# A change to a kernel

A Trainium2 kernel in Tile. Each change is traced through the code before it is run; then its result is given, and at the end why.

## The inputs

From the reference program:

~~~python
D_MODEL = 1024
BATCH = 1
SEQ = 512
DEPTH = 2
CHUNK = 64
Q_BLOCK = 128
EPS = 1e-6
ROPE_THETA = 10000.0
SB_HEAD_DIM = 64
SB_WIDTH = D_MODEL // 2
SB_HEADS = SB_WIDTH // SB_HEAD_DIM
DF_HEAD_DIM = 64
DF_WIDTH = D_MODEL - SB_WIDTH
DF_HEADS = DF_WIDTH // (2 * DF_HEAD_DIM)
MIX_WIDTH = SB_WIDTH + DF_WIDTH
PROJ_WIDTH = 3 * SB_WIDTH + 3 * DF_WIDTH
D_FF = 4 * D_MODEL
kernel_name = "hybrid_stickbreak_diffattn_sqrelu"
_drawn_inputs = setup_inputs
def setup_inputs(seed: int = 0) -> dict:
    key = jax.random.key(seed)
    ks = jax.random.split(key, 14)
    f32 = jnp.float32
    out_scale = (2.0 * DEPTH) ** -0.5
    x = jax.random.normal(ks[0], (BATCH, SEQ, D_MODEL), f32)
    w_in = jax.random.normal(ks[1], (DEPTH, D_MODEL, PROJ_WIDTH), f32) * D_MODEL ** -0.5
    w_o = jax.random.normal(ks[2], (DEPTH, MIX_WIDTH, D_MODEL), f32) * (MIX_WIDTH ** -0.5) * out_scale
    attn_norm = 1.0 + 0.02 * jax.random.normal(ks[3], (DEPTH, D_MODEL), f32)
    subln_norm = 1.0 + 0.02 * jax.random.normal(ks[4], (DEPTH, 2 * DF_HEAD_DIM), f32)
    lam_q1 = 0.1 * jax.random.normal(ks[5], (DEPTH, DF_HEAD_DIM), f32)
    lam_k1 = 0.1 * jax.random.normal(ks[6], (DEPTH, DF_HEAD_DIM), f32)
    lam_q2 = 0.1 * jax.random.normal(ks[7], (DEPTH, DF_HEAD_DIM), f32)
    lam_k2 = 0.1 * jax.random.normal(ks[8], (DEPTH, DF_HEAD_DIM), f32)
    mlp_norm = 1.0 + 0.02 * jax.random.normal(ks[9], (DEPTH, D_MODEL), f32)
    w_ff1 = jax.random.normal(ks[10], (DEPTH, D_MODEL, D_FF), f32) * D_MODEL ** -0.5
    w_ff2 = jax.random.normal(ks[11], (DEPTH, D_FF, D_MODEL), f32) * (D_FF ** -0.5) * out_scale
    final_norm = 1.0 + 0.02 * jax.random.normal(ks[12], (D_MODEL,), f32)
    return {"x": x, "w_in": w_in, "w_o": w_o, "attn_norm": attn_norm,
            "subln_norm": subln_norm, "lam_q1": lam_q1, "lam_k1": lam_k1,
            "lam_q2": lam_q2, "lam_k2": lam_k2, "mlp_norm": mlp_norm,
            "w_ff1": w_ff1, "w_ff2": w_ff2, "final_norm": final_norm}
def setup_inputs(seed=0):
    import zlib
    import numpy as np
    out = dict(_drawn_inputs(seed))
    spreads = {}
    factors = {'attn_norm': 4.3, 'subln_norm': 8.0, 'mlp_norm': 3.566, 'final_norm': 2.888}
    for name, (base, spread) in spreads.items():
        noise = np.random.default_rng([zlib.crc32(name.encode()), seed]).standard_normal(out[name].shape)
        drawn = base * np.exp(spread * noise) if base else spread * noise
        out[name] = __import__('jax').numpy.asarray(drawn.astype(out[name].dtype))
    for name, factor in factors.items():
        out[name] = (out[name] * factor).astype(out[name].dtype)
    return out
~~~

## The kernel

This version passes the check below. Parts that the changes do not touch are left out, as marked.

~~~python
import math
from contextlib import ExitStack
import concourse.bass as bass
import concourse.tile as tile
from concourse import mybir
from concourse.masks import make_identity
from concourse._compat import with_exitstack
F32 = mybir.dt.float32
F32R = mybir.dt.float32r
BF16 = mybir.dt.bfloat16
AF = mybir.ActivationFunctionType
ALU = mybir.AluOpType
AX = mybir.AxisListType
PSUM = bass.MemoryType.PSUM
P = 128
S = 512
D = 1024
L = 2
FF = 4096
KC = D // P
FC = FF // P
GROUPS = 4
GP = FC // GROUPS // 2
EPS = 1e-6
SCALE = 0.125
NEG = -1.0e30
MMC = 0.000422
ORDER = ("d0", "w0", "d1", "w1", "d2", "w2", "d3", "w3", "s0", "u0", "s1", "u1", "s2", "u2", "s3", "u3")
LAG2, LAG3, KSB = 2, 3, 7
MTB = 1
TB = 5
RST = 2
WARM = 10
RA, RB, DLY_V = (21, 20), (32, 31), 3.5
MAN = ()
_CTX = {}
DLY_R, DLY_D, DLY_S = 3.5, 8.0, 6.0
TAIL, ATT, DENSE, CAP = 6.0, 54.0, 145.0, 0.1
FORMS = ("11", "x3", "x2", "22", "x1", "21", "x4")
SIDE = {"11": 0, "x4": 1, "21": 2, "x3": 3, "x1": 4, "x2": 5, "22": 6}
HOME = {"11": 0, "x1": 0, "x3": 1, "x2": 1, "x4": 1, "22": 2, "21": 2}
CAME = (4, 5, 6, 7, 0, 1, 2, 3)
QUADS = ("11", "12", "22", "21")
SBQ, SBK, SBV, DFQ, DFK, DFV = (i * 512 for i in range(6))
def _unit_list():
    units = []
    def qk(l, cq, ck, b):
        units.append(("p", l, cq + b * P))
        units.append(("p", l, ck + b * P))
# ... lines 50 to 69 left out
_UNITS = _unit_list()
_RING = [i for i, u in enumerate(_UNITS) if u[0] != "f"]
_SLOT = {u: n for n, u in enumerate(_RING)}
_QUAD = [(l, g, q, c) for l in range(L) for g in range(GROUPS) for c in range(GP // 2) for q in QUADS]
class _Weights:
    def __init__(self, nc, dram, rawp, splp):
        self.nc, self.dram, self.rawp = nc, dram, rawp
        self.loaded = self.split = self.used = self.turn = 0
        self.raw, self.tiles, self.home, self.then = {}, {}, {}, {}
        self.depth = 3
        self.pools = [splp]
        self.owner = {}
    def load(self, n):
        while self.loaded < min(n, len(_RING)):
            i = _RING[self.loaded]
            t = self.rawp.tile([P, 1024], F32, tag="raw", name=f"raw{i}")
            self.nc.sync.dma_start(t, self.dram[self.loaded])
            self.raw[i] = t
            self.loaded += 1
    def split_part(self, i, a, b):
# ... lines 90 to 92 left out
        if i not in self.tiles:
# ... lines 94 to 96 left out
            hi = self.pools[k // 2].tile([P, 1024], F32R, tag="whi", name=f"whi{i}")
            lo = self.pools[k // 2].tile([P, 1024], F32R, tag="wlo", name=f"wlo{i}")
# ... lines 99 to 102 left out
        self.last = h, nc.vector.tensor_tensor(
            out=lo[:, a:b], in0=raw[:, a:b], in1=hi[:, a:b].bitcast(F32), op=ALU.subtract)
    def spot(self, i):
        n = 2 * len(self.pools) if _UNITS[i][0] in "1f" else 2
        return self.turn % n if self.turn < n else 0
    def do_split(self, n, ahead=None):
        while self.split < min(n, len(_UNITS)):
            i = self.split
# ... lines 111 to 122 left out
            for fn in self.then.pop(i, ()):
                fn()
    def next(self, kind, alone=False):
        i = self.used
        assert _UNITS[i][0] in kind
        self.used += 1
        if i > 0 and not alone:
            self.do_split(i + 2 * len(self.pools), i)
        return self.tiles.pop(i)
@with_exitstack
def trunk(ctx, tc, xT, w, w2, gains, gfin, lamv, cos, sin, out):
    nc = tc.nc
    cp = ctx.enter_context(tc.tile_pool(name="cp", bufs=1))
    wraw = ctx.enter_context(tc.tile_pool(name="wraw", bufs=3))
    wspl = ctx.enter_context(tc.tile_pool(name="wspl", bufs=2))
    ps = ctx.enter_context(tc.tile_pool(name="ps", bufs=2, space=PSUM))
    banks = {"t": 2, "mm": 2, "s": 3, "o": 1}
    turn = [0]
    def bank(tag, name):
        if tag == "any":
            tag = ("mm", "s", "s", "mm", "s")[turn[0] % 5]
            turn[0] += 1
        return ps.tile([P, 512], F32, tag=tag, name=name, bufs=banks[tag])
    if MAN:
        ctx.enter_context(tc.manual_schedule(engines={getattr(mybir.EngineType, e) for e in MAN}))
    W = _Weights(nc, w, wraw, wspl)
    cp.tile([P, 96], F32, tag="lead", name="lead")
    x = cp.tile([P, KC, S], F32, tag="x", name="x")
    h_hi = cp.tile([P, KC, S], F32R, tag="h_hi", name="h_hi")
    h_lo = cp.tile([P, KC, S], F32R, tag="h_lo", name="h_lo")
    ssq = cp.tile([P, S], F32, tag="ssq", name="ssq")
    rbc = cp.tile([P, S], F32, tag="rbc", name="rbc")
    cos_t = cp.tile([P, S], F32, tag="cos", name="cos_t")
    sin_t = cp.tile([P, S], F32, tag="sin", name="sin_t")
    edge = cp.tile([P, S], F32, tag="edge", name="edge")
    ident = edge[:, 384:512]
    lam_sm = cp.tile([P, L, 2], F32, tag="lamsm", name="lam_sm")
    lam_ex = cp.tile([P, L, 2], F32, tag="lamex", name="lam_ex")
    g_all = cp.tile([P, 42], F32, tag="g", name="g_all")
    nc.scalar.dma_start(g_all, gains)
    raws = [wraw.tile([P, 1024], F32, tag="raw", name=f"raw{i}") for i in range(2)]
# ... lines 164 to 172 left out
    ones = cp.tile([P, 1], F32, tag="ones", name="ones")
    nc.vector.memset(ones, 1.0)
    mhalf = cp.tile([P, 4], F32, tag="mhalf", name="mhalf")
    nc.vector.memset(mhalf, -0.5)
    nc.gpsimd.memset(edge[:, 0:384], 0.0)
    prime = cp.tile([P, 1], F32, tag="prime", name="prime")
# ... lines 179 to 183 left out
    def gcol(which, l, c):
        i = {"attn": l * 8, "mlp": 16 + l * 8, "final": 32, "sub": 40 + l}[which] + c
        return g_all[:, i : i + 1]
    nlam = cp.tile([P, L], F32, tag="nlam", name="nlam")
    gsub = cp.tile([P, L], F32, tag="gsub", name="gsub")
    rcol = cp.tile([P, 4], F32, tag="rcol", name="rcol")
    ms = cp.tile([P, 4], F32, tag="ms", name="ms")
    chi = cp.tile([P, 4], F32R, tag="chi", name="chi")
    clo = cp.tile([P, 4], F32, tag="clo", name="clo")
    ones_r = cp.tile([P, 1], F32R, tag="onesr", name="ones_r")
    nc.vector.memset(ones_r.bitcast(F32), 1.0)
    fin = cp.tile([P, 24], F32, tag="fin", name="fin")
    cp.tile([P, 88], F32, tag="trail", name="trail")
    def split(hi, lo, src):
        nc.scalar.activation(hi, src, AF.Copy)
        nc.vector.tensor_tensor(out=lo, in0=src, in1=hi.bitcast(F32), op=ALU.subtract)
    def make_h(c, g):
        a = nc.scalar.activation(h_hi[:, c, :], x[:, c, :], AF.Copy, scale=g)
        return a, nc.vector.scalar_tensor_tensor(
            out=h_lo[:, c, :], in0=x[:, c, :], scalar=g, in1=h_hi[:, c, :].bitcast(F32),
            op0=ALU.mult, op1=ALU.subtract)
    def add_sq(c, first, sqt, eng=nc.gpsimd):
        if first:
            return nc.scalar.activation(ssq, x[:, c, :], AF.Square), None
        sq = sqt("sq")
        s = nc.scalar.activation(sq, x[:, c, :], AF.Square)
        return s, eng.tensor_tensor(out=ssq, in0=ssq, in1=sq, op=ALU.add)
    def behind(a, b):
        tc.add_manual_dep(a.ins, b.ins.name, mybir.DependencyInfo(
            mybir.DependencyClass.NoSync, mybir.DependencyReason.DATA), reason="order")
    def rms_a(src, inv_n, col, name, eng, dgt, floor=None):
        pt = bank("t", "rs_" + name)
        if RST and eng is not nc.gpsimd or RST == 2:
            for j in range(4):
                nc.tensor.transpose(pt[:, j * P : (j + 1) * P], src[:, j * P : (j + 1) * P], ident)
            nc.vector.tensor_reduce(out=ms, in_=pt.rearrange("p (j f) -> p j f", j=4), axis=AX.X, op=ALU.add)
            if floor is None:
                nc.vector.tensor_scalar(out=ms, in0=ms, scalar1=inv_n, scalar2=EPS, op0=ALU.mult, op1=ALU.add)
            else:
                nc.vector.scalar_tensor_tensor(
                    out=ms, in0=ms, scalar=inv_n, in1=floor, op0=ALU.mult, op1=ALU.add)
        else:
            for j in range(4):
                nc.tensor.matmul(pt[:, j : j + 1], src[:, j * P : (j + 1) * P], ones, start=True, stop=True)
            nc.vector.tensor_scalar(out=ms, in0=pt[:, 0:4], scalar1=inv_n, scalar2=EPS, op0=ALU.mult, op1=ALU.add)
        nc.gpsimd.tensor_tensor(out=col, in0=ms, in1=mhalf, op=ALU.pow)
        nc.vector.tensor_copy(chi, col)
        nc.vector.tensor_sub(clo, col, chi.bitcast(F32))
        dg_hi, dg_lo = dgt("dgh" + name), dgt("dgl" + name)
        idb = ident.unsqueeze(1).to_broadcast([P, 4, P])
        eng.tensor_mul(
            dg_hi.rearrange("p (j t) -> p j t", j=4), idb, chi.bitcast(F32).unsqueeze(2).to_broadcast([P, 4, P]))
        eng.tensor_mul(
            dg_lo.rearrange("p (j t) -> p j t", j=4), idb, clo.unsqueeze(2).to_broadcast([P, 4, P]))
        return dg_hi, dg_lo
    def rms_b(bc, name, dg, tag="t"):
        dg_hi, dg_lo = dg
        pb = bank(tag, "rb_" + name)
        nc.tensor.matmul(pb, ones_r.to_broadcast([P, P]), dg_hi, start=True, stop=False)
        nc.tensor.matmul(pb, ones_r.to_broadcast([P, P]), dg_lo, start=False, stop=True)
        nc.scalar.copy(bc, pb)
    def three(pt, a, b, first, last):
        ah, al = a
        bh, bl = b
        nc.tensor.matmul(pt, ah, bh, start=first, stop=False)
        nc.tensor.matmul(pt, ah, bl, start=False, stop=False)
        nc.tensor.matmul(pt, al, bh, start=False, stop=last)
    def hpair(c):
        return h_hi[:, c, :], h_lo[:, c, :]
    def wpair(u, c, n=P):
        return u[0][:, c * n : (c + 1) * n], u[1][:, c * n : (c + 1) * n]
    def block(name, tag="mm"):
        pt = bank(tag, name)
        u = W.next("px" if name[0] == "p" else "1")
        for c in range(KC):
            three(pt, wpair(u, c), hpair(c), c == 0, c == KC - 1)
            yield pt if c == KC - 1 else None
    def constants(a2):
        nc.sync.dma_start(cos_t, cos)
        nc.sync.dma_start(sin_t, sin)
        lam_in = a2.tile([P, L * 4 * 64], F32, tag="t", name="lam_in", bufs=TB)
        nc.sync.dma_start(lam_in, lamv.partition_broadcast(P))
        lam4 = lam_in.rearrange("p (l j d) -> p l j d", l=L, j=4)
        lam_pr = a2.tile([P, L, 2, 128], F32, tag="t", name="lam_pr", bufs=TB)[:, :, :, 0:64]
        for l in range(L):
            for m in range(2):
                nc.vector.tensor_mul(lam_pr[:, l, m, :], lam4[:, l, 2 * m, :], lam4[:, l, 2 * m + 1, :])
                nc.vector.tensor_reduce(out=lam_sm[:, l, m : m + 1], in_=lam_pr[:, l, m, :], axis=AX.X, op=ALU.add)
        nc.scalar.activation(lam_ex.rearrange("p l m -> p (l m)"), lam_sm.rearrange("p l m -> p (l m)"), AF.Exp)
        for l in range(L):
# ... lines 274 to 278 left out
    for l in range(L):
        with ExitStack() as actx:
            ap_ = actx.enter_context(tc.tile_pool(name=f"at{l}", bufs=1))
            a2 = actx.enter_context(tc.tile_pool(name=f"a2{l}", bufs=2))
            a3 = actx.enter_context(tc.tile_pool(name=f"a3{l}", bufs=2))
            md_hi = ap_.tile([P, 4, S], F32R, tag="mdh", name=f"mdh{l}")
            md_lo = ap_.tile([P, 4, S], F32R, tag="mdl", name=f"mdl{l}")
            vs = ap_.tile([P, 4, 8, P], F32R, tag="vs", name=f"vs{l}")
            vd_hi = ap_.tile([P, 4, 512], F32R, tag="vdh", name=f"vdh{l}")
            vd_lo = ap_.tile([P, 4, 512], F32R, tag="vdl", name=f"vdl{l}")
            ms_hi, ms_lo = vd_hi, vd_lo
            zt = []
            for i in range(2):
                zh = ap_.tile([P, 512], F32R, tag=f"zh{i}", name=f"zh{l}_{i}")
                zl = ap_.tile([P, 512], F32R, tag=f"zl{i}", name=f"zl{l}_{i}")
                nc.gpsimd.memset(zh[:, 0:128].bitcast(F32), 0.0)
                nc.gpsimd.memset(zl[:, 0:128].bitcast(F32), 0.0)
                zt.append((zh, zl))
            zn = [0]
            def tt(name):
                return a2.tile([P, S], F32, tag="t", name=name, bufs=TB)
            def tr(name):
                return a2.tile([P, S], F32R, tag="dg", name=name)
            def parts(name):
                return a2.tile([P, 2, 2, S], F32R, tag="hl", name=name)
# ... lines 304 to 310 left out
            else:
                pts, opened = opened_by.pop()
            first = W.split
            for i in range(2):
                W.home[first + i] = tuple(
                    m[:, 2 * i : 2 * i + 2, :].rearrange("p e t -> p (e t)") for m in (md_hi, md_lo))
            if l:
                W.do_split(first + 1)
                opened = W.last
            came = CAME if l else range(KC)
            squares = [add_sq(c, n == 0, tt, nc.vector) for n, c in enumerate(came)]
            behind(squares[0][0], opened[0])
            behind(squares[1][1], opened[1])
            for a, b in zip(squares[1:], squares):
                behind(a[0], b[0])
            W.do_split(first + 1)
            if l == 0:
                behind(squares[2][0], W.last[0])
                behind(squares[2][1], W.last[1])
            W.do_split(first + 2)
            if l:
                behind(squares[4][0], W.last[0])
                behind(squares[4][1], W.last[1])
            else:
                constants(a2)
            def evict_v(pt, kind, b, which):
                t = tt(f"tv{l}{kind}{b}")
                nc.vector.tensor_mul(t, pt, rbc)
                def rest():
                    tv = bank("s" if kind == "u" else "t", f"vT{l}{kind}{b}")
                    for tb in range(4):
                        nc.tensor.transpose(tv[:, tb * P : (tb + 1) * P], t[:, tb * P : (tb + 1) * P], ident)
                    if kind == "u":
                        hi, lo = (vs[:, :, 2 * b : 2 * b + 2, a : a + 64] for a in (0, 64))
                        src = tv.rearrange("p (t h e) -> p t h e", t=4, h=2)
                    else:
                        hi, lo = (v[:, :, b * P : (b + 1) * P] for v in (vd_hi, vd_lo))
                        src = tv.rearrange("p (t e) -> p t e", t=4)
                    nc.scalar.activation(hi, src, AF.Copy)
                    nc.vector.tensor_tensor(out=lo, in0=src, in1=hi.bitcast(F32), op=ALU.subtract)
                    ready[("vs" if kind == "u" else "vd", b)] = clock[0] + 1.5
# ... lines 352 to 358 left out
            def defer(delay, fn):
                later.append((clock[0] + delay, fn))
                later.sort(key=lambda e: e[0])
            def stack_tiles(kind, b, which):
                nm = f"{l}{kind}{b}{which}"
                out = [a2.tile([P, 2, S], F32R, tag="st" + which, name="st" + nm)]
                if which == "k":
                    out.append(a2.tile([P, 2, S], F32R, tag="kl", name="kl" + nm))
                stacks[(kind, b, which)] = out
                return out
            def move(dst, src):
                nc.sync.dma_start(dst.bitcast(F32), src.bitcast(F32))
            def evict_s(pt, kind, b, which):
                nm = f"{l}{kind}{b}{which}"
# ... lines 373 to 387 left out
                if which == "k":
                    ready[(kind, b)] = clock[0] + DLY_S
            def evict_d(pt, kind, b, which):
                nm = f"{l}{kind}{b}{which}"
                u, v = tt("u" + nm), tt("v" + nm)
                nc.vector.tensor_mul(u, pt, cos_t)
                nc.vector.tensor_mul(v, pt, sin_t)
                if which == "q":
                    heads[("x", b)] = (u, v)
                    return
                u1, v1 = heads.pop(("x", b))
                def rest():
                    nc.gpsimd.tensor_sub(u1, u1, v)
                    nc.gpsimd.tensor_add(v1, v1, u)
                    q, = stack_tiles(kind, b, "q")
                    k = stack_tiles(kind, b, "k")
                    hl = parts("hl" + nm)
                    for j, o in enumerate((u1, v1)):
                        split(hl[:, 0, j, :], hl[:, 1, j, :], o)
                        to = slice(64 * j, 64 * j + 64)
                        for m in range(2):
                            rq = slice(32 * m, 32 * m + 32)
                            rk = slice(64 + 32 * m, 64 + 32 * m + 32)
                            move(q[to, m, :], hl[rq, :, j, :])
                            for half in range(2):
                                move(k[half][to, m, :], hl[rk, half, j, :].unsqueeze(1).to_broadcast([32, 2, S]))
                    ready[(kind, b)] = clock[0] + DLY_D
                defer(DLY_R, rest)
            def scores(pt, st, m, i):
                wd = P * (i + 1)
                wp = max(wd, 256)
                q = st["q"][0]
                k, kl = st["k"]
                qs = slice(i * P, (i + 1) * P)
                nc.tensor.matmul(pt[:, 0:wp], q[:, m, qs], k[:, m, 0:wp], start=True, stop=False)
                nc.tensor.matmul(pt[:, 0:wp], q[:, m, qs], kl[:, m, 0:wp], start=False, stop=True)
            def s1_sb(u):
                b, m, half = u["b"], u["m"], u["half"]
                st = {w: stacks[("s", b, w)] for w in "qk"}
                u["w"] = []
                for i in (2 * half, 2 * half + 1):
# ... lines 429 to 432 left out
                    keep = a2.tile([P, S], F32, tag="ks", name="keep" + nm, bufs=KSB)
                    sig = a2.tile([P, S], F32, tag="ks", name="sig" + nm, bufs=KSB)
                    C = a3.tile([P, S + 1], F32, tag="C", name="C" + nm)
                    nc.scalar.activation(keep[:, 0:wd], pt[:, 0:wd], AF.Sigmoid, scale=-1.0)
                    ends["sig"] = nc.scalar.activation(sig[:, 0:wd], pt[:, 0:wd], AF.Sigmoid)
                    nc.gpsimd.memset(C[:, wd : wd + 1], 0.0)
                    nc.vector.tensor_tensor_scan(
                        out=C[:, 0:wd][:, ::-1], data0=keep[:, 0:wd][:, ::-1], data1=edge[:, S - wd : S][:, ::-1],
                        initial=0.0, op0=ALU.mult, op1=ALU.add)
                    nc.gpsimd.tensor_mul(sig[:, 0:wd], sig[:, 0:wd], C[:, 1 : wd + 1])
                    u["w"].append(sig)
                    yield max(wd, 256) * 2 * MMC
            def s1_df(u):
# ... lines 446 to 448 left out
                if half == 0:
                    tops[b] = a3.tile([P, 4], F32, tag="top", name=f"top{l}{b}", bufs=3)
                top = tops[b]
                for i in (2 * half, 2 * half + 1):
                    wd = P * (i + 1)
                    nm = f"{l}d{b}{i}"
                    sm = a3.tile([P, 5], F32, tag="sm", name="sm" + nm, bufs=4)
                    sums = (top[:, i : i + 1], sm[:, 2:3])
                    pr = []
                    both = bank("s", f"S{nm}") if wd <= 256 else None
                    for m in range(2):
                        pt = bank("s", f"S{nm}{m}") if both is None else both[:, 256 * m : 256 * m + 256]
                        scores(pt, st, m, i)
                        p = a2.tile([P, S], F32, tag="ks", name=f"p{nm}{m}", bufs=KSB)
                        if both is None:
                            nc.vector.memset(pt[0:64, wd - 64 : wd], NEG)
                            nc.vector.tensor_reduce(
                                out=sm[:, m : m + 1], in_=pt[:, 0:wd], axis=AX.X, op=ALU.max, negate=True)
                        elif m == 1:
                            nc.vector.memset(both.rearrange("p (m k) -> p m k", m=2)[0:64, :, wd - 64 : wd], NEG)
                            nc.vector.tensor_reduce(
                                out=sm[:, 0:2], in_=both.rearrange("p (m k) -> p m k", m=2)[:, :, 0:wd],
                                axis=AX.X, op=ALU.max, negate=True)
                        pr.append((p, pt))
                        if both is None or m == 1:
                            for mm, (pp, ss) in enumerate(pr):
                                if both is None and mm < m:
                                    continue
                                ends["exp"] = nc.scalar.activation(
                                    pp[:, 0:wd], ss[:, 0:wd], AF.Exp, bias=sm[:, mm : mm + 1],
                                    accum_out=sums[mm])
                        if m == 0 and both is None:
                            yield max(wd, 256) * 2 * MMC
                    pr = [pp for pp, _ in pr]
# ... lines 483 to 486 left out
                    nc.vector.scalar_tensor_tensor(
                        out=pr[0][:, 0:wd], in0=pr[1][:, 0:wd], scalar=sm[:, 4:5], in1=pr[0][:, 0:wd],
                        op0=ALU.mult, op1=ALU.add)
                    u["w"].append(pr[0])
                    yield max(wd, 256) * (2 if both is None else 4) * MMC
            def table(fn, last):
                a = nc.scalar.activation(prime, mhalf[:, 0:1], fn)
                behind(a, last)
            def s2(u):
                half = u["half"]
                nm = f"{l}{u['kind']}{u['b']}{u['m']}{half}"
                u["wT"] = {}
                for bk in range(half + 1):
# ... lines 500 to 512 left out
                    else:
                        zh = a2.tile([P, 512], F32R, tag="fh", name="fh" + nm, bufs=1)
                        zl = a2.tile([P, 512], F32R, tag="fl", name="fl" + nm, bufs=1)
# ... lines 516 to 523 left out
            def s3(u):
# ... lines 525 to 530 left out
                for kb in range(n):
                    wh, wl = u["wT"][kb]
                    if kind == "s":
                        v = vs[:, kb, 2 * b + m, :]
                        nc.tensor.matmul(o, v, wh, start=(kb == 0), stop=False)
                        nc.tensor.matmul(o, v, wl, start=False, stop=(kb == n - 1))
                    else:
                        three(o, (vd_hi[:, kb, b * P : (b + 1) * P], vd_lo[:, kb, b * P : (b + 1) * P]), (wh, wl),
                              kb == 0, kb == n - 1)
                    if kb % 2 and kb < n - 1:
                        yield 2 * 256 * (2 if kind == "s" else 3) * MMC
                if half == 1:
                    o = heads.pop(key)
                    if kind == "s":
                        if m == 0:
                            heads[("mt", b)] = a2.tile([P, S], F32, tag="mt", name=f"mt{l}{b}", bufs=MTB)
                        mt = heads[("mt", b)]
                        oc = tt(f"oc{l}{b}{m}")[0:64, :]
                        nc.scalar.copy(oc, o[64:128, :])
                        nc.vector.tensor_add(mt[64 * m : 64 * m + 64, :], o[0:64, :], oc)
                        if m == 1:
                            split(ms_hi[:, b, :], ms_lo[:, b, :], mt)
                    else:
                        os_ = a2.tile([P, S], F32, tag="mt", name=f"os{l}{b}", bufs=MTB)
# ... lines 555 to 557 left out
                        rc = a3.tile([P, 4], F32, tag="rc", name=f"rc{l}{b}")
# ... lines 559 to 570 left out
            def ok(key):
                return ready.get(key, 1e9) <= clock[0]
            late = []
            def start_norm():
                b, os_, sqo, rc = late[0]
                floor = a3.tile([P, 4], F32, tag="floor", name=f"floor{l}{b}")
                nc.vector.scalar_tensor_tensor(
                    out=floor, in0=tops[b], scalar=EPS, in1=tops[b], op0=ALU.mult, op1=ALU.mult)
                dgs[b] = rms_a(sqo, 1.0 / P, rc, f"d{l}{b}", nc.gpsimd, tr, floor)
                return 0.43
            def finish():
                b, os_, _, _ = late.pop(0)
                rb = tt(f"rb{l}{b}")
                rms_b(rb, f"d{l}{b}", dgs[b], "s")
                nc.gpsimd.tensor_mul(os_, os_, rb)
                split(md_hi[:, b, :], md_lo[:, b, :], os_)
                return 0.43
            def behind_scores(i, stage):
                n = len(units)
                if stage == 1:
                    yield start_norm()
                if 0 <= i - LAG2 < n:
                    yield from s2(units[i - LAG2])
                if stage == 2:
                    yield finish()
                if 0 <= i - LAG3 < n:
                    while not ok(("v" + units[i - LAG3]["kind"], units[i - LAG3]["b"])):
                        yield 0
                    yield from s3(units[i - LAG3])
            def attn():
                n = len(units)
                stage = 0
                for i in range(n + LAG3):
                    stage = stage + 1 if late else 0
                    rest = behind_scores(i, stage)
                    if i < n:
# ... lines 607 to 610 left out
                        for cost in front:
# ... lines 612 to 615 left out
                            while nxt == 0:
                                nxt = next(rest, None)
                                if nxt is not None:
                                    yield nxt
                    yield from rest
# ... lines 621 to 640 left out
            def dense(pts):
# ... lines 642 to 650 left out
                for item in ORDER[1:]:
                    kind, b = item[0], int(item[1])
                    for which in ("qk" if kind in "ds" else "v"):
                        name = f"p{l}{kind}{b}{which}"
                        for pt in block(name, "s" if step in (16, 24, 32) else "mm"):
# ... lines 656 to 658 left out
                            if step == RB[l]:
                                rms_b(rbc, f"a{l}", dgs["a"])
                                nc.vector.tensor_mul(cos_t, cos_t, rbc)
                                nc.vector.tensor_mul(sin_t, sin_t, rbc)
                            yield 3 * 0.216
                        held.append((pt, kind, b, which))
                        if step >= RB[l]:
                            for args in held:
# ... lines 667 to 669 left out
            at = attn()
            done = 2 * KC * 3 * 0.216 if l else 0.0
            spent = credit = 0.0
            live = True
            for cost in dense(pts if l else None):
                done += cost
                clock[0] = done + spent
                while later and later[0][0] <= clock[0]:
                    later.pop(0)[1]()
                credit = min(credit + cost * (ATT - spent) / max(DENSE - TAIL - done, 1.0), CAP)
                while live and credit > 0:
                    c = next(at, None)
                    if c is None:
                        live = False
                    elif c == 0:
                        credit = 0.0
                    else:
# ... lines 687 to 690 left out
            for c in at:
                left += c
            print("attn", l, "dense", done, "spent", spent, "left", left)
            if l < L - 1:
                table(AF.Exp, ends["sig"])
            for _ in wo(0):
                pass
        with ExitStack() as fctx:
            fp = fctx.enter_context(tc.tile_pool(name=f"ff{l}", bufs=1))
            f2 = fctx.enter_context(tc.tile_pool(name=f"f2{l}", bufs=2))
            last = l == L - 1
            y = {f: fp.tile([P, 2, 512], F32, tag="y" + f, name=f"y{f}_{l}") for f in FORMS}
            def quad(g, q, c):
                return w2[((l * GROUPS + g) * GP // 2 + c) * len(QUADS) + QUADS.index(q)]
            kept = [[fp.tile([P, 1024], F32, tag=f"q{k}{c}", name=f"q{k}{c}_{l}0") for c in range(GP // 2)] for k in range(3)]
            i0 = W.used
            def unit(g, form, c):
                return i0 + g * (2 * GP + len(FORMS) * GP // 2) + 2 * GP + FORMS.index(form) * GP // 2 + c
            def fetch(g, form, c):
                k = HOME[form]
                if g:
                    kept[k][c] = fp.tile([P, 1024], F32, tag=f"q{k}{c}", name=f"q{k}{c}_{l}{g}")
                W.raw[unit(g, form, c)] = kept[k][c]
                nc.sync.dma_start(kept[k][c], quad(g, "12" if form == "x3" else form, c))
                if form == "x3":
                    nc.gpsimd.dma_start(kept[k][c], quad(g, "22", c), accum_op=ALU.add)
            def grow(g, form, q, c):
                t = kept[HOME[form]][c]
                if q == form:
                    nc.sync.dma_start(t, quad(g, q, c))
                else:
                    nc.gpsimd.dma_start(t, quad(g, q, c), accum_op=ALU.add)
                W.raw[unit(g, form, c)] = t
            for g in range(GROUPS):
                for c in range(GP // 2):
                    for form, fn, args in (
                            ("11", grow, (g, "x1", "12", c)), ("x3", grow, (g, "x2", "11", c)),
                            ("x2", grow, (g, "x4", "21", c)), ("22", grow, (g, "21", "21", c)),
                            ("x1", fetch, (g + 1, "11", c)), ("x4", fetch, (g + 1, "x3", c)),
                            ("21", fetch, (g + 1, "22", c))):
                        if g + 1 < GROUPS or fn is grow:
                            W.then.setdefault(unit(g, form, c), []).append(lambda fn=fn, args=args: fn(*args))
            for form in ("11", "x3", "22"):
                for c in range(GP // 2):
                    fetch(0, form, c)
            W.pools.append(f2)
            def evict_u(pt, g, k, forms):
                pair, which = k // 2, k % 2
                nm = f"{l}{g}{pair}"
                if which == 0:
                    forms[pair] = (
                        fp.tile([P, 8, 256], F32, tag="F", name="F" + nm),
                        fp.tile([P, 7, 256], F32R, tag="Ah", name="Ah" + nm, bufs=GP),
                        fp.tile([P, 7, 256], F32R, tag="Al", name="Al" + nm, bufs=GP))
# ... lines 745 to 748 left out
                if which == 0:
                    split(hi[:, 0, :], lo[:, 0, :], F[:, 1, :])
                    return
                split(hi[:, 1:3, :], lo[:, 1:3, :], F[:, 2:4, :])
                nc.vector.tensor_tensor(
                    out=F[:, 4:6, :], in0=F[:, 1:3, :], in1=F[:, 0:1, :].to_broadcast([P, 2, 256]), op=ALU.subtract)
                for o, i, j in ((6, 5, 1), (7, 6, 3)):
                    nc.vector.scalar_tensor_tensor(
                        out=F[:, o, :], in0=F[:, i, :], scalar=-1.0, in1=F[:, j, :], op0=ALU.mult, op1=ALU.subtract)
                split(hi[:, 3:7, :], lo[:, 3:7, :], F[:, 4:8, :])
            fresh = set(FORMS) - ({"21", "22", "x1", "x4"} if last else set())
            home = {(1, 0): "21", (1, 1): "22", (0, 0): "x4", (0, 1): "x3"}
            def place(tb, j):
                return y[home[(tb // 2, j)]][:, tb % 2, :]
            def gather(form, banks_, rs=(0, 1)):
                for r in rs:
                    o = y[form][:, r, :]
                    if form in fresh:
                        nc.scalar.copy(o, banks_[r])
                    else:
                        nc.vector.tensor_add(o, o, banks_[r])
                if 1 in rs:
                    fresh.discard(form)
            def join(to, by):
                nc.vector.tensor_add(y[to], y[to], y[by])
            def merge(to, by):
                nc.gpsimd.dma_start(
                    y[to].rearrange("p a t -> p (a t)"), y[by].rearrange("p a t -> p (a t)"), accum_op=ALU.add)
            def forth(tb, j):
                pt = bank("t", f"xT{tb}{j}")
                for k in range(4):
                    nc.tensor.transpose(pt[:, k * P : (k + 1) * P], x[:, 4 * j + k, tb * P : (tb + 1) * P], ident)
                if j == 0:
                    nc.scalar.copy(place(tb, j), pt)
                elif tb < 2:
                    nc.scalar.activation(y["x1"][:, tb, :], pt, AF.Copy, scale=-1.0)
                else:
                    nc.vector.scalar_tensor_tensor(
                        out=place(tb, j), in0=pt, scalar=-1.0, in1=y["x1"][:, tb - 2, :], op0=ALU.mult, op1=ALU.subtract)
            def back(c):
                pt = bank("t", f"yT{l}{c}")
                for tb in range(4):
                    nc.tensor.transpose(pt[:, tb * P : (tb + 1) * P], place(tb, c // 4)[:, c % 4 * P : (c % 4 + 1) * P], ident)
                nc.vector.tensor_tensor(
                    out=x[:, c, :], in0=x[:, c, :], in1=pt, op=ALU.add if c < 4 else ALU.subtract)
                return make_h(c, gcol("attn", l + 1, c))
            def square(tb, j):
                nc.scalar.activation(
                    ft(f"junk{tb}{j}"), place(tb, j), AF.Square, accum_out=fin[:, 4 * tb + 4 + j : 4 * tb + 5 + j])
            def root(tb):
                m = [fin[:, 4 * tb + 4 + n : 4 * tb + 5 + n] for n in range(4)]
                nc.vector.tensor_scalar(out=m[2], in0=m[0], scalar1=m[1], scalar2=D * EPS, op0=ALU.add, op1=ALU.add)
                nc.gpsimd.tensor_tensor(out=m[3], in0=m[2], in1=mhalf[:, 0:1], op=ALU.pow)
            def weigh(tb, j):
                o = place(tb, j)
                nc.vector.tensor_mul(o, o, (cos_t, sin_t)[j])
            def store(tb, j, weighed, eng=nc.sync):
                o = place(tb, j)
                r = fin[:, 4 * tb + 7 : 4 * tb + 8]
                if weighed:
                    nc.scalar.activation(o, o, AF.Copy, scale=r)
                else:
                    nc.vector.scalar_tensor_tensor(
                        out=o, in0=o, scalar=r, in1=(cos_t, sin_t)[j], op0=ALU.mult, op1=ALU.mult)
                eng.dma_start(out[tb, :, 512 * j : 512 * j + 512], o)
            spare = []
            def ft(name):
                if len(spare) < 4:
                    spare.append(None)
                    if len(spare) == 1:
                        spare[0] = fp.tile([P, 8, 256], F32, tag="F", name=f"spare{l}")
                n = turn[0] = turn[0] + 1
                return spare[0][:, 2 * (n % 4) : 2 * (n % 4) + 2, :].rearrange("p a t -> p (a t)")
            def diagonals():
                f = fp.tile([P, 4, S], F32R, tag="F", name=f"diag{l}")
                parts_ = iter((f[:, 0, :], f[:, 1, :]))
                return lambda name: next(parts_)
            for g in range(GROUPS):
                forms = {}
                end = g == GROUPS - 1
                if g == 1:
                    if not last:
                        nc.sync.dma_start(cos_t, cos)
                        nc.sync.dma_start(sin_t, sin)
                    else:
                        nc.sync.dma_start(cos_t, gfin[0:512].partition_broadcast(P))
                        nc.sync.dma_start(sin_t, gfin[512:1024].partition_broadcast(P))
                if g == 2 and last:
                    nc.scalar.activation(cos_t, cos_t, AF.Copy, scale=math.sqrt(D))
                    nc.scalar.activation(sin_t, sin_t, AF.Copy, scale=-math.sqrt(D))
                waiting = []
                for k in range(2 * GP):
                    for n, pt in enumerate(block(f"f{l}_{g}_{k}", "any")):
                        if (g, k, n) == (0, 0, 6):
                            dg = rms_a(ssq, 1.0 / D, rcol, f"m{l}", nc.vector, diagonals())
                        if (g, k, n) == (0, 2, 4):
                            rms_b(rbc, f"m{l}", dg)
                    waiting.append((pt, k))
                    if g == 0 and k < 2:
                        continue
                    for one, i in waiting:
                        evict_u(one, g, i, forms)
                    waiting = []
                    if last and g == 0:
                        for tb in (2 * (k % 2), 2 * (k % 2) + 1) if k > 3 else ():
                            forth(tb, 1 - k // 6)
                for f, form in enumerate(FORMS):
                    to = [bank((("s", "s"), ("s", "o"), ("mm", "mm"))[f % 3][r], f"{form}{l}{g}{r}") for r in range(2)]
                    work = [(c, i, r) for c in range(GP // 2) for i in range(2) for r in range(2)]
                    tail = end and form == "x4"
                    if tail and last:
                        work.sort(key=lambda e: e[2])
                    held = {}
                    for n, (c, i, r) in enumerate(work):
                        if c not in held:
                            held[c] = W.next("f")
                        u = held[c]
                        _, hi, lo = forms[2 * c + i]
                        rs = slice(r * P, r * P + P)
                        mine = [m for m, e in enumerate(work) if e[2] == r]
                        three(to[r], (hi[:, SIDE[form], rs], lo[:, SIDE[form], rs]), wpair(u, i, 512),
                              n == mine[0], n == mine[-1])
                        if tail and last and n == 3:
                            gather("x4", to, (0,))
                            square(0, 0)
                            for tb in (2, 3):
                                root(tb)
                            weigh(2, 0)
                            root(0)
                            for j in (1, 0):
                                store(2, j, True)
                        if end and not last and (form, n) in (("21", 5), ("21", 7), ("x4", 1), ("x4", 3)):
                            h = back({"21": 4, "x4": 6}[form] + (n % 4 == 3))
                    if tail:
                        break
                    gather(form, to)
                    if not end:
                        continue
                    if form == "11":
                        merge("x2", "11")
                        merge("21", "11")
                    elif form == "x3":
                        merge("x4", "x3")
                    elif form == "x2":
                        merge("x3", "x2")
                        merge("x4", "x2")
                    elif form == "22":
                        join("22", "x2")
                    elif form == "x1":
                        join("x3", "x1")
                        join("22", "x1")
                        if last:
                            for tb in (0, 1, 2, 3):
                                square(tb, 1)
                            for tb in (0, 1):
                                weigh(tb, 1)
                    elif form == "21" and last:
                        for tb in (2, 3):
                            square(tb, 0)
                        for tb in (2, 3):
                            weigh(tb, 1)
            if last:
                gather("x4", to, (1,))
                store(3, 1, True)
                square(1, 0)
                store(0, 0, False)
                root(1)
                store(3, 0, False)
                store(0, 1, True)
                store(1, 0, False)
                store(1, 1, True, nc.scalar)
            else:
                W.pools.pop()
                us = [W.next("x", i == 1) for i in range(2)]
                pts = [bank("mm", f"p{l + 1}{i}") for i in range(2)]
                gather("x4", to)
                for n, c in enumerate(CAME):
                    if n in (3, 5):
                        for c_ in (n - 3, n - 2):
                            h = back(c_)
                    for i in range(2):
                        three(pts[i], wpair(us[i], c), hpair(c), n == 0, c == CAME[-1])
                opened_by.append((pts, h))
def _layout(inputs):
    import numpy as np
    w_in, w_o, w1, w2 = (np.asarray(inputs[k]) for k in ("w_in", "w_o", "w_ff1", "w_ff2"))
    wu = np.zeros((len(_RING), P, 1024), np.float32)
    for i, n in enumerate(_RING):
        u = _UNITS[n]
        kind, l = u[0], u[1]
        if kind == "p":
            blk = w_in[l, :, u[2] : u[2] + P]
        elif kind == "x":
            c = [cb + P * u[2] + 64 * m + 32 * u[3] for cb in (DFQ, DFK) for m in range(2)]
            blk = np.concatenate([w_in[l, :, a : a + 32] for a in c], 1)
        elif kind == "o":
            blk = w_o[l, 512 * u[2] : 512 * u[2] + 512, 256 * u[3] : 256 * u[3] + 256]
        else:
# ... lines 947 to 961 left out
    inv = (1.0 / (np.float32(10000.0) ** (np.arange(0, 64, 2, dtype=np.float32) / np.float32(64)))).astype(np.float32)
    ang = (np.arange(S, dtype=np.float32)[None, :] * inv[:, None]).astype(np.float64)
    cs, sn_ = np.cos(ang).astype(np.float32), np.sin(ang).astype(np.float32)
    return {
        "xT": xT,
        "w": wu,
# ... lines 968 to 974 left out
def kernel(**inputs):
# ... lines 976 to 979 left out
    from concourse.bass_utils import run_bass_kernel_spmd as _run
    nc = _bacc.Bacc("TRN2", target_bir_lowering=False, num_devices=1, dynamic_dma_scratch_size=1024)
    laid = _layout(inputs)
    arrays, args = {}, []
    for name, a in laid.items():
        arrays[f"in_{name}"] = a
        args.append(nc.dram_tensor(f"in_{name}", a.shape, _mybir.dt.from_np(a.dtype), kind="ExternalInput").ap())
    args.append(nc.dram_tensor("out_xT", (4, P, D), F32, kind="ExternalOutput").ap())
    with _tile.TileContext(nc, **_CTX) as tc:
        trunk(tc, *args)
    r = _run(nc, [arrays], core_ids=[0])
    return _np.ascontiguousarray(r.results[0]["out_xT"]).reshape(1, S, D)
~~~

## The check

Each version is built for the chip and then run in the instruction-level simulator with its race detector on. The run must end, and the outputs must be finite and agree with the reference within bounds. A version can fail by a data race, a semaphore race, a deadlock, NaN or inf, wrong values, a read of memory that it has not written, or a refusal by the build. The simulator fills memory that was never written with NaN and refuses most reads of bytes that still belong to an earlier tile. Tile gives a tile its slot at its first write; tiles of one tag take their slots in the order in which the code first writes them, while other ready work may be reordered; a deadlock over slots is found when the kernel is built. The race detector takes semaphore waits and drains, with what follows from them, as order. Queue order serves between TensorE's matmuls and transposes, except in the row-tile case below; on another engine it does not order a compute instruction's write after an earlier compute instruction's read, whatever the distance. It also counts as data races, when nothing orders them, two engines on one PSUM bank and 32-partition quadrant, reads included; two matmuls from different row tiles of one tiling mode into one bank and quadrant; and two Pool instructions in which different Q7 cores both read or both write the same 16 partitions, the cores being counted from each operand's start partition. A wait on an engine's compute instruction covers its earlier compute instructions. Most reads of SBUF or PSUM bytes last written under another tensor's name are refused, padding included.

## Change 1, to the kernel above

~~~diff
--- before.py
+++ after.py
@@ -397,8 +397,8 @@
                     return
                 u1, v1 = heads.pop(("x", b))
                 def rest():
-                    nc.gpsimd.tensor_sub(u1, u1, v)
-                    nc.gpsimd.tensor_add(v1, v1, u)
+                    nc.vector.tensor_sub(u1, u1, v)
+                    nc.vector.tensor_add(v1, v1, u)
                     q, = stack_tiles(kind, b, "q")
                     k = stack_tiles(kind, b, "k")
                     hl = parts("hl" + nm)
@@ -764,11 +764,12 @@
                 for r in rs:
                     o = y[form][:, r, :]
                     if form in fresh:
-                        nc.scalar.copy(o, banks_[r])
+                        done = nc.scalar.copy(o, banks_[r])
                     else:
-                        nc.vector.tensor_add(o, o, banks_[r])
+                        done = nc.vector.tensor_add(o, o, banks_[r])
                 if 1 in rs:
                     fresh.discard(form)
+                return done
             def join(to, by):
                 nc.vector.tensor_add(y[to], y[to], y[by])
             def merge(to, by):
@@ -793,24 +794,30 @@
                     out=x[:, c, :], in0=x[:, c, :], in1=pt, op=ALU.add if c < 4 else ALU.subtract)
                 return make_h(c, gcol("attn", l + 1, c))
             def square(tb, j):
-                nc.scalar.activation(
+                return nc.scalar.activation(
                     ft(f"junk{tb}{j}"), place(tb, j), AF.Square, accum_out=fin[:, 4 * tb + 4 + j : 4 * tb + 5 + j])
             def root(tb):
                 m = [fin[:, 4 * tb + 4 + n : 4 * tb + 5 + n] for n in range(4)]
-                nc.vector.tensor_scalar(out=m[2], in0=m[0], scalar1=m[1], scalar2=D * EPS, op0=ALU.add, op1=ALU.add)
+                s = nc.vector.tensor_scalar(
+                    out=m[2], in0=m[0], scalar1=m[1], scalar2=D * EPS, op0=ALU.add, op1=ALU.add)
                 nc.gpsimd.tensor_tensor(out=m[3], in0=m[2], in1=mhalf[:, 0:1], op=ALU.pow)
+                return s
             def weigh(tb, j):
                 o = place(tb, j)
-                nc.vector.tensor_mul(o, o, (cos_t, sin_t)[j])
-            def store(tb, j, weighed, eng=nc.sync):
+                return nc.vector.tensor_mul(o, o, (cos_t, sin_t)[j])
+            def store(tb, j, weighed):
                 o = place(tb, j)
                 r = fin[:, 4 * tb + 7 : 4 * tb + 8]
                 if weighed:
-                    nc.scalar.activation(o, o, AF.Copy, scale=r)
+                    done = nc.scalar.activation(o, o, AF.Copy, scale=r)
                 else:
-                    nc.vector.scalar_tensor_tensor(
+                    done = nc.vector.scalar_tensor_tensor(
                         out=o, in0=o, scalar=r, in1=(cos_t, sin_t)[j], op0=ALU.mult, op1=ALU.mult)
-                eng.dma_start(out[tb, :, 512 * j : 512 * j + 512], o)
+                (nc.scalar if weighed else nc.sync).dma_start(out[tb, :, 512 * j : 512 * j + 512], o)
+                return done
+            def in_order(*steps):
+                for p, q in zip(steps[1:], steps):
+                    behind(p, q)
             spare = []
             def ft(name):
                 if len(spare) < 4:
@@ -839,7 +846,7 @@
                 waiting = []
                 for k in range(2 * GP):
                     for n, pt in enumerate(block(f"f{l}_{g}_{k}", "any")):
-                        if (g, k, n) == (0, 0, 6):
+                        if (g, k, n) == (0, 1, 0):
                             dg = rms_a(ssq, 1.0 / D, rcol, f"m{l}", nc.vector, diagonals())
                         if (g, k, n) == (0, 2, 4):
                             rms_b(rbc, f"m{l}", dg)
@@ -869,14 +876,8 @@
                         three(to[r], (hi[:, SIDE[form], rs], lo[:, SIDE[form], rs]), wpair(u, i, 512),
                               n == mine[0], n == mine[-1])
                         if tail and last and n == 3:
-                            gather("x4", to, (0,))
-                            square(0, 0)
-                            for tb in (2, 3):
-                                root(tb)
-                            weigh(2, 0)
-                            root(0)
-                            for j in (1, 0):
-                                store(2, j, True)
+                            first = [gather("x4", to, (0,)), weigh(2, 1), root(2), root(3), weigh(3, 1), root(0)]
+                            squares = [square(2, 0), square(3, 0), square(0, 0), store(2, 1, True)]
                         if end and not last and (form, n) in (("21", 5), ("21", 7), ("x4", 1), ("x4", 3)):
                             h = back({"21": 4, "x4": 6}[form] + (n % 4 == 3))
                     if tail:
@@ -902,21 +903,12 @@
                                 square(tb, 1)
                             for tb in (0, 1):
                                 weigh(tb, 1)
-                    elif form == "21" and last:
-                        for tb in (2, 3):
-                            square(tb, 0)
-                        for tb in (2, 3):
-                            weigh(tb, 1)
             if last:
-                gather("x4", to, (1,))
-                store(3, 1, True)
-                square(1, 0)
-                store(0, 0, False)
-                root(1)
-                store(3, 0, False)
-                store(0, 1, True)
-                store(1, 0, False)
-                store(1, 1, True, nc.scalar)
+                first += [gather("x4", to, (1,)), store(0, 0, False), None, store(2, 0, False)]
+                squares += [square(1, 0), store(3, 1, True), store(0, 1, True)]
+                first[-2] = root(1)
+                in_order(*first, store(1, 0, False), store(3, 0, False))
+                in_order(*squares, store(1, 1, True))
             else:
                 W.pools.pop()
                 us = [W.next("x", i == 1) for i in range(2)]
~~~

### Trace

1. The hunks, in order.
 - `evict_d`: `tensor_sub(u1, u1, v)` and `tensor_add(v1, v1, u)` go from gpsimd to vector; SBUF tag "t" tiles.
 - `gather` returns its last instruction; it reads PSUM banks and writes `y[form]`.
 - `square`, `root`, `weigh` return instructions; they touch `fin`, `y`, `cos_t`, `sin_t`, and tag "F" through `ft`.
 - `store` loses `eng`; the queue is scalar if weighed, else sync.
 - `in_order` is new: `behind` edges along a list.
 - `rms_a` of the MLP norm moves from (0,0,6) to (0,1,0); a "t" bank, the "F" diagonals.
 - Tail at n == 3: new lists `first` and `squares`, with other calls.
 - The `form == "21" and last` block is removed.
 - The end of the last layer is rebuilt through `first`, `squares` and two `in_order` calls.

2. `evict_d`. The operands are [128, 512] F32 tiles of SBUF, all starting at partition 0, so the two SBUF inputs share a start quadrant and the Vector hang condition in the Trainium skill's VectorE page does not arise. `u1` is written in place by the first, `v1` by the second; the second reads `u`, not `u1`. The mathematics is unchanged. `split(hl..., o)` reads the results through the same tiles, so Tile's tracked dependencies carry the wait. Closed.

3. `rms_a` moved. Does the "F" tag or the "t" bank get misordered? `diagonals()` takes an F tile written at (0,1,0). `evict_u` for k = 0 and 1 is held back by `if g == 0 and k < 2: continue`, so the first `F` of `evict_u` is written after block k = 2. `rms_b(rbc, ..., dg)` is issued at (0,2,4), inside block 2 and before that. The diagonals are first written before they are read, and their readers are traced before the next F tile. `rbc` is written before `evict_u` runs. Nothing breaks here.

4. Engines along the lists. For the last layer `fresh` is FORMS without "21", "22", "x1", "x4", so `gather("x4", ...)` takes the `else` branch: a vector `tensor_add`. `root` returns its vector `tensor_scalar`; `weigh` is vector; `store(.., False)` is vector. So `first` is all vector. `square` and `store(.., True)` are scalar, so `squares` is all scalar. NoSync edges therefore stay within one engine, where they only set queue order.

5. Can the edges form a cycle? The final vector chain is G0, weigh21, root2, root3, weigh31, root0, G1, S00, root1, S20, S10, S30. The scalar chain is sq20, sq30, sq00, S21, sq10, S31, S01, S11. Cross edges forward: sq00 after G0; sq10 after G1; root1 after sq10; S21 after the pow of root2 and weigh21; S31 after root3's pow and weigh31. sq10 sits behind S21, which needs only root2 and weigh21, both before G1. root1 waits for sq10; S20 waits for root1, and sq10 does not wait for S20. `first[-2] = root(1)` fills the None slot: after `+=` the last two entries are None and S20, so index -2 is right. The edge S20 behind a later-traced root1 resembles `behind(squares[2][0], W.last[0])`, where the split is also traced afterwards. On tracked accesses no cycle shows so far.

6. Data flow through `fin`. The columns of tb are 4tb+4 to 4tb+7: j = 0 sum, j = 1 sum, mean term, root. For tb = 2: 12, 13, 14, 15. `root(2)` reads `m[0]` = column 12 and `scalar1=m[1]` = column 13. Column 13 is written by `square(2, 1)`, in the retained `form == "x1"` block, which runs `square(tb, 1)` for all four tb before the forms "21" and "x4". Who writes column 12? Only `square(2, 0)`, by `accum_out=fin[:, 12:13]`.

7. Trace order of `square(2, 0)`. In the old code the "21" block called it before the tail. That block is removed. The new tail reads:
 `first = [gather("x4", to, (0,)), weigh(2, 1), root(2), root(3), weigh(3, 1), root(0)]`
 `squares = [square(2, 0), square(3, 0), square(0, 0), store(2, 1, True)]`
 Python evaluates the first list completely before the second. So `root(2)` is traced before `square(2, 0)`, `root(3)` (columns 16 and 17) before `square(3, 0)`, and `root(0)` (columns 4 and 5) before `square(0, 0)`. Tile derives dependencies from trace order: `root(2)`'s read of column 12 has no earlier writer, while `square(2, 0)`'s write becomes a write after that read, placed behind it. The manual edges do not help: `in_order` joins only within each list, never a root to a square.

8. Could column 12 hold something earlier? `fin = cp.tile([P, 24], F32, tag="fin", ...)` has its own tag in a bufs=1 pool, and no `memset(fin...)` is printed; the lines printed after it set only other tiles. Printed writers of `fin` are `square` (j columns) and `root` (columns 4tb+6 and 4tb+7). None touches 4, 12 or 16 before the tail: layer 0 does not call them, since `square` and `root` run only under `last`. Hidden lines in `constants` and elsewhere cannot be seen, but they precede no printed use of `fin`. So 12, 16 and 4 are unwritten at the read, and the simulator holds NaN there.

9. By contrast `root(1)` is placed after `square(1, 0)` in trace order, `first[-2] = root(1)` following the `squares +=` line. Only tb = 2, 3 and 0 are hit. Following NaN: columns 14 and 15 become NaN, and `store(2, 1, True)` scales `out` rows by it. The read of unwritten bytes comes first.

10. Remaining places. `gather(..., (0,))` at n == 3: `work` is sorted by r, eight entries, and n = 3 closes r = 0 with stop. The bank tagged to[0] is finished; to[1] lies in another. `weigh(2, 1)` multiplies `y["22"]`, whose joins are traced earlier. `place(2, 0)` is now stored unweighed with `cos_t` in `store(2, 0, False)`, so each block is weighed exactly once. The weighed DMAs go on scalar, a legal HWDGE queue.

11. Weighing. The lists, queues and Vector swap hold. The reads of `fin` columns 12, 16 and 4 ahead of their only printed writers are certain on every schedule, since Tile orders the later write after the read. The forecast is a read of never-written memory, with NaN following from it as the alternative label.

Verdict before the run: it reads memory that it has not written, or goes out of bounds (chance of passing: 3 in 100).

### Result

The version read memory that it had not written, or went out of bounds.

~~~text
RuntimeError: Attempt to read data for sbuf tensor fin_130 (id: 30) accessed memory that's uninitialized
~~~

## Trying a fix

Step 7 found it: the message's `fin_130` is the tile `fin`, whose columns 12, 16 and 4 are read by `root(2)`, `root(3)` and `root(0)` before the `square` calls that write them are traced. The squares must be traced between `gather` and the roots.

~~~diff
--- before.py
+++ after.py
@@ -877,6 +877,8 @@
                               n == mine[0], n == mine[-1])
                         if tail and last and n == 3:
-                            first = [gather("x4", to, (0,)), weigh(2, 1), root(2), root(3), weigh(3, 1), root(0)]
-                            squares = [square(2, 0), square(3, 0), square(0, 0), store(2, 1, True)]
+                            first = [gather("x4", to, (0,)), weigh(2, 1)]
+                            squares = [square(2, 0), square(3, 0), square(0, 0)]
+                            first += [root(2), root(3), weigh(3, 1), root(0)]
+                            squares.append(store(2, 1, True))
                         if end and not last and (form, n) in (("21", 5), ("21", 7), ("x4", 1), ("x4", 3)):
                             h = back({"21": 4, "x4": 6}[form] + (n % 4 == 3))
~~~

Each root now follows both of its sums, and `store(2, 1, True)` still follows `root(2)` and `weigh(2, 1)`. Both lists keep their contents and order. The new waits run from the vector roots to three squares, of which only `square(0, 0)` needs the first `gather`, so no cycle appears. The edge that puts `store(2, 0, False)` behind the later-traced `root(1)` remains untested, as do the moved norm and scalar stores; the risk is moderate to small. Chance of passing: 86 in 100.

The patched version passed the check.

The run confirms that tracing the three squares before `root(2)`, `root(3)` and `root(0)` cures the fault; the patched version was not run on a chip. Both lists keep their order and nothing of the change is given up. The cause's "must be traced between `gather` and the roots" holds only for `square(0, 0)`: the other two read `y["21"]`, gathered earlier. `root(1)` needed no mending. No run tested the moved norm or the scalar stores alone.

## Why change 1 failed

Tile takes dependencies from the order in which the code issues instructions, and Python evaluates one list in full before the next. A read traced before its producer gets no wait on it. In the kernel first shown, the `form == "21"` block called `square(2, 0)` and `square(3, 0)` earlier, and `square(0, 0)` stood before `root(0)`. A chip would be harmed: by the code the row scale would be computed from whatever bytes lay in the column (not run).

The trace in hindsight. Steps 6 and 7 decided it. One sentence of step 8 is false: it says that the left-out lines precede no printed use of `fin`, but those in `constants` run in layer 0, before the tail.

The message settles only that part of `fin` was unwritten; it names no column. The patched version keeps the Vector swap, the `rms_a` move and both `in_order` calls, so the closings of steps 2, 3, 5 and 10 hold in the simulator as far as the check goes. The NaN of step 9 was never reached.

To carry over. When calls that issue instructions are regrouped into Python lists to set an order, check that each producer is still called before its consumer, here each `square(tb, 0)` before `root(tb)`. Manual edges within one list add no data dependency on the other.
